# A change to a kernel

A Trainium2 kernel in raw Bass. Each change is traced through the code before it is run; then its result is given, and at the end why.

## The inputs

From the reference program:

~~~python
D_MODEL = 1024
BATCH = 1
SEQ = 128
DEPTH = 1
DEC_BATCH = 1
DEC_SEQ = 512
PAST_LEN = 128
GRID_W = 64
SSD_EXPAND = 2
SSD_D_INNER = SSD_EXPAND * D_MODEL
SSD_HEADDIM = 64
SSD_HEADS = SSD_D_INNER // SSD_HEADDIM
SSD_GROUPS = 8
D_STATE = 128
CONV_W = 5
CHUNK = 128
XBC_DIM = SSD_D_INNER + 2 * SSD_GROUPS * D_STATE
N_HEADS = 16
N_KV_HEADS = 4
HEAD_DIM = D_MODEL // N_HEADS
Q_BLOCK = 128
ROPE_THETA = 10000.0
N_KEYS = 128
N_EXPERTS = N_KEYS * N_KEYS
PEER_HEADS = 8
PEER_TOPK = 16
PEER_DQ = 256
TOK_BLOCK = 128
EPS = 1e-6
IN_SIZES = (SSD_D_INNER, XBC_DIM, SSD_HEADS, SSD_HEADS, N_HEADS * HEAD_DIM,
            N_KV_HEADS * HEAD_DIM, N_KV_HEADS * HEAD_DIM, D_MODEL, D_MODEL)
IN_DIM = SSD_D_INNER + XBC_DIM + 2 * SSD_HEADS + N_HEADS * HEAD_DIM + 2 * N_KV_HEADS * HEAD_DIM + 2 * D_MODEL
kernel_name = "hybrid_ssd_gqa_peer_diffusion_step"
~~~

The reference program's inputs, by name, type and shape:

~~~text
x_prompt: float32 [1, 128, 1024]
x_sample: float32 [1, 512, 1024]
cache_k: float32 [1, 1, 128, 4, 64]
cache_v: float32 [1, 1, 128, 4, 64]
state_ssm_fwd: float32 [1, 1, 32, 64, 128]
state_ssm_bwd: float32 [1, 1, 32, 64, 128]
c: float32 [1, 1024]
c_ctx: float32 [1024]
w_ada: float32 [1, 1024, 6144]
b_ada: float32 [1, 6144]
norm1_w: float32 [1, 1024]
norm2_w: float32 [1, 1024]
w_in: float32 [1, 1024, 9792]
conv_w: float32 [1, 5, 4096]
conv_b: float32 [1, 4096]
a_log_f: float32 [1, 32]
a_log_b: float32 [1, 32]
dt_bias_f: float32 [1, 32]
dt_bias_b: float32 [1, 32]
d_skip: float32 [1, 32]
ssd_norm_w: float32 [1, 2048]
w_ssd_out: float32 [1, 2048, 1024]
q_norm_w: float32 [1, 64]
k_norm_w: float32 [1, 64]
w_attn_out: float32 [1, 1024, 1024]
w_o: float32 [1, 1024, 1024]
w_pq: float32 [1, 1024, 2048]
peer_keys: float32 [1, 8, 2, 128, 128]
peer_u: float32 [1, 16384, 1024]
peer_v: float32 [1, 16384, 1024]
final_norm_w: float32 [1024]
~~~

## The kernel

This version passes the check below. Parts that the changes do not touch are left out, as marked.

~~~python
from contextlib import ExitStack
import concourse.bass as bass
from concourse import mybir
F32 = mybir.dt.float32
F32R = mybir.dt.float32r
U32 = mybir.dt.uint32
BF16 = mybir.dt.bfloat16
ALU = mybir.AluOpType
ACT = mybir.ActivationFunctionType
AX = mybir.AxisListType
P = 128
D = 1024
KD = D // P
# ... lines 14 to 23 left out
PH, TOPK, NKEYS = 8, 16, 128
SLOTS = PH * TOPK
NTS = 2
TS = NTS * P
TD = T - TS
# ... lines 29 to 60 left out
class Stream:
    def __init__(self, nc, K):
        self.nc, self.K = nc, K
    def load(self, sp, n, slot):
        K = self.K
# ... lines 66 to 69 left out
    def hi(self, act, n, slot, tensor_through=True):
        K = self.K
# ... lines 72 to 74 left out
        self.nc.scalar.activation(K.whi[slot][:, :], K.raw[slot][:, :], ACT.Copy).then_inc(K.w_hi_done, 1)
    def lo(self, dve, n, slot):
        K = self.K
        dve.wait_ge(K.w_hi_done, n + 1)
        self.nc.vector.tensor_tensor(K.wlo[slot][:, :], K.raw[slot][:, :], K.whi[slot][:, :].bitcast(F32),
                                     ALU.subtract).then_inc(K.w_lo_done, 1)
    def ready(self, pe, n):
        pe.wait_ge(self.K.w_lo_done, n + 1)
def mm3(nc, out, lhs, rhs, first, last):
    (lh, ll), (rh, rl) = lhs, rhs
    nc.tensor.matmul(out, lh, rh, start=first, stop=False)
    nc.tensor.matmul(out, lh, rl, start=False, stop=False)
    return nc.tensor.matmul(out, ll, rh, start=False, stop=last)
def phase_modulate(nc, K, ctx):
    S = Stream(nc, K)
    sem = K.phase_semaphores(ctx)
# ... lines 91 to 153 left out
    def _(act):
# ... lines 155 to 166 left out
        for t in range(NT):
            for h in range(2):
                act.wait_ge(xT_done, 2 * t + h + 1)
                nc.scalar.activation(xT[:, 4 * h:4 * h + 4, t * P:(t + 1) * P], ps_x[t % 3][h][:, :, :], ACT.Copy).then_inc(xT_ev, 1)
        act.wait_ge(ada_used, 2)
        nc.scalar.activation(row[:, :], ps_row[:, :], ACT.Copy).then_inc(row_done, 1)
        act.wait_ge(dtw_in, 16)
        act.wait_ge(xT_done, 2 * NT)
        nc.scalar.activation(dtwh[:, :], dtw[:, :], ACT.Copy).then_inc(dtw_hi, 1)
# ... lines 176 to 184 left out
        for h in range(2):
            nc.scalar.activation(dtT[0:64, h * TH:(h + 1) * TH], ps_dt[h][0:64, 0:TH], ACT.Copy).then_inc(dt_ev, 1)
        K.leave(act)
    @block.vector
    def _(dve):
        K.enter(dve)
        def split(kd):
# ... lines 192 to 194 left out
            nc.vector.tensor_tensor(K.hT[1][:, kd, :], xT[:, kd, :], K.hT[0][:, kd, :].bitcast(F32), ALU.subtract).then_inc(hlo_done, 1)
# ... lines 196 to 217 left out
        nc.vector.tensor_tensor(dtwl[:, :], dtw[:, :], dtwh[:, :].bitcast(F32), ALU.subtract).then_inc(dtw_lo, 1)
# ... lines 219 to 223 left out
    K.x_turned, K.ada_taken, K.steps_split, K.steps_moved, K.lows_done = xT_done, ada_used, dtw_lo, dt_ev, hlo_done
    K.steps_mm, K.masks_made = dt_mm, iota_done
    @block.tensor
    def _(pe):
# ... lines 228 to 261 left out
        for kd in range(KD):
# ... lines 263 to 268 left out
            for t in range(NT):
                tc = slice(t * P, (t + 1) * P)
                mm3(nc, K.bank[t][:, 0:UC], (K.hT[0][:, kd, tc], K.hT[1][:, kd, tc]), (wh[:, kd, :], wl[:, kd, :]), kd == 0, kd == KD - 1)
        pe.drain().then_inc(K.hilo_free, 1)
        K.leave(pe)
def phase_tokens(nc, K, ctx):
    S = Stream(nc, K)
    sem = K.phase_semaphores(ctx)
# ... lines 277 to 392 left out
    def _(act):
        K.enter(act)
        def square(i, t):
# ... lines 396 to 398 left out
            if i == 2:
                nc.scalar.activation(K.vals[:, t, :], ps[t][:, n:2 * UC], ACT.Copy).then_inc(v_done, 1)
# ... lines 401 to 405 left out
        def evacuate(g):
# ... lines 407 to 414 left out
            nc.scalar.activation(out, ps_t[n % 2][:, :, :], ACT.Copy).then_inc(tr_ev, 1)
# ... lines 416 to 423 left out
        for i in range(PAIRS):
# ... lines 425 to 437 left out
            if i == 0:
                act.wait_ge(ada_used, 2)
                nc.scalar.activation(row[:, :], ps_row[:, :], ACT.Copy).then_inc(row_ev, 1)
# ... lines 441 to 454 left out
    def _(dve):
# ... lines 456 to 462 left out
        def normed(i, t):
# ... lines 464 to 496 left out
            for f, (j, op) in enumerate(((0, ALU.subtract), (1, ALU.add))):
                link(nc.vector.tensor_tensor(t1[:, 0:n], a, tab(0, j), ALU.mult))
                link(nc.vector.tensor_tensor(t2[:, 0:n], b, tab(1, 1 - j), ALU.mult))
                last = nc.vector.tensor_tensor(qo[:, :, :, f, :], t1[:, 0:n], t2[:, 0:n], op)
# ... lines 501 to 562 left out
    def _(pe):
# ... lines 564 to 598 left out
        def unit(u):
# ... lines 600 to 602 left out
            for t in range(NT):
# ... lines 604 to 609 left out
                for kd in range(KD):
                    mm = mm3(nc, ps[t][:, s * UC:(s + 1) * UC], (K.hT[0][:, kd, tc], K.hT[1][:, kd, tc]),
# ... lines 612 to 646 left out
def phase_attention(nc, K, ctx):
    S = Stream(nc, K)
    sem = K.phase_semaphores(ctx)
# ... lines 650 to 661 left out
    KW = T
# ... lines 663 to 667 left out
    ps_s = ctx.enter_context(nc.psum_tensor("a_ps", [P, 2, 2 * 512], F32))
# ... lines 669 to 681 left out
    scores, scores0 = ps_s[:, :, 0:KW], ps_s[:, :, KW:KW + P]
# ... lines 683 to 776 left out
    def _(dve):
        K.enter(dve)
        dve.wait_ge(par_in, 32)
        def maxima(j):
            dve.wait_ge(sc_done, 2 * j + 2)
            ins = nc.vector.tensor_reduce(nmax[:, j, :, 0], scores, axis=AX.X, op=ALU.max, negate=True)
# ... lines 783 to 838 left out
        K.last_output = lambda dve: output(len(PARTS) - 1)
        K.last_convolution = last_convolution
        K.leave(dve)
    @block.scalar
    def _(act):
        K.enter(act)
        act.wait_ge(zero, 1)
        def exponentials(j, e):
# ... lines 847 to 849 left out
            ins = nc.scalar.activation(prob[j % 2][:, e, :], scores[:, e, :], ACT.Exp, bias=nb[:, j, e, 0:1], scale=SCALE,
# ... lines 851 to 855 left out
        def evacuate(j, e):
# ... lines 857 to 862 left out
            nc.scalar.activation(PT[i % 2][:, e, 0:4, at:at + P], ps_t[:, :, :], ACT.Copy)
            if first(j):
                nc.scalar.activation(PT0[:, e, :], first_turn, ACT.Copy)
            nc.scalar.activation(PT[i % 2][:, e, 4, at:at + P], last_turn, ACT.Copy).then_inc(ptev, 1)
        def conv_input(m):
# ... lines 868 to 872 left out
            nc.scalar.activation(cin[:, m % 2, PAD:PAD + P], ps_p[:, 0, 0:P], ACT.Copy)
            nc.scalar.activation(cin[:, m % 2, 2 * PAD + P:2 * PAD + TH], ps_p[:, 0, P:TH], ACT.Copy)
            nc.scalar.activation(cin[:, m % 2, 2 * PAD + TH:2 * PAD + T], ps_p[:, 1, 0:TH], ACT.Copy).then_inc(cin_done, 1)
# ... lines 876 to 891 left out
        K.last_silu = lambda act: silu(GROUPS - 1)
        K.leave(act)
    K.last_store, K.xc_out = (lambda sp: store_xc(sp, GROUPS - 1)), xc_out
    K.all_sums, K.outputs_copied = pv_done, oev
def phase_attn_out(nc, K, ctx):
    S = Stream(nc, K)
    sem = K.phase_semaphores(ctx)
# ... lines 899 to 944 left out
    def _(act):
        K.enter(act)
        for q in range(4):
# ... lines 948 to 950 left out
            nc.scalar.activation(oT[0][:, 2 * q:2 * q + 2, :], K.QT[:, 2 * q:2 * q + 2, :], ACT.Copy).then_inc(oh_done, 1)
        S.hi(act, U_AT + 1, 1)
        K.last_silu(act)
        for i in range(N_AT):
# ... lines 955 to 957 left out
            for b in range(4):
                nc.scalar.activation(yb[i % 2][:, b, :], ps[i % 2][b][:, :], ACT.Copy).then_inc(ev_done, 1)
# ... lines 960 to 963 left out
    def _(dve):
        K.enter(dve)
        for q in range(4):
# ... lines 967 to 969 left out
            nc.vector.tensor_tensor(oT[1][:, 2 * q:2 * q + 2, :], K.QT[:, 2 * q:2 * q + 2, :],
                                    oT[0][:, 2 * q:2 * q + 2, :].bitcast(F32), ALU.subtract).then_inc(ol_done, 1)
# ... lines 972 to 976 left out
    K.yb_evicted, K.yb_out = ev_done, out_done
def phase_ssd(nc, K, ctx):
    S = Stream(nc, K)
    sem = K.phase_semaphores(ctx)
# ... lines 981 to 1018 left out
    def per_head(ap, n):
        return ap.unsqueeze(len(ap.shape)).to_broadcast(list(ap.shape) + [n])
# ... lines 1021 to 1157 left out
    def _(pe):
# ... lines 1159 to 1208 left out
        def piece(u, i):
# ... lines 1210 to 1213 left out
            if s == 0:
# ... lines 1215 to 1217 left out
                for k in range(KD):
                    mm = mm3(nc, ps_z[:, :], (K.hT[0][:, k, tc], K.hT[1][:, k, tc]), (wh[:, k, :], wl[:, k, :]),
# ... lines 1220 to 1256 left out
    def _(act):
        K.enter(act)
        nc.scalar.activation(dAh[:, :, :], K.dtA[:, :, :], ACT.Copy).then_inc(dA_hi, 1)
        nc.scalar.activation(gtr[:, :], K.tri_gt[:, :], ACT.Copy).then_inc(masks_r, 1)
        nc.scalar.activation(ltr[:, :], K.tri_lt[:, :], ACT.Copy).then_inc(masks_r, 1)
        act.wait_ge(dA_lo, 1)
        def token_major(a):
# ... lines 1264 to 1268 left out
            nc.scalar.activation(xb[g % 2][:, c, :], ps_tr, ACT.Copy).then_inc(xb_done, 1)
        def chunk_states(a):
# ... lines 1271 to 1278 left out
            nc.scalar.activation(st[:, ORDER[k]], ps_st[:, :, :], ACT.Copy).then_inc(st_done, 1)
        def backward_rT(b):
            g, c = b // NT, b % NT
            for r, part in ((0, dAh[:, :, :].bitcast(F32)), (1, K.dtA)):
                for h in range(HPG):
                    at = 4 * g + HEADS + h
                    ins = nc.scalar.activation(rT[:, 1, r, h, :], K.tri_ge[:, :], ACT.Copy, scale=part[:, c, at:at + 1])
# ... lines 1286 to 1291 left out
        def evacuate(u, i):
            if u % 2 == 0:
# ... lines 1294 to 1300 left out
                nc.scalar.activation(z[:, i, :], ps_z[:, :], ACT.Copy).then_inc(z_copied, 1)
# ... lines 1302 to 1305 left out
            elif i % 2:
# ... lines 1307 to 1310 left out
                nc.scalar.activation(gst[n % 2][:, :, :], ps_g[:, :, 0:TH], ACT.Copy).then_inc(g_copied, 1)
# ... lines 1312 to 1340 left out
    def _(dve):
        K.enter(dve)
        dve.wait_ge(dA_hi, 1)
        nc.vector.tensor_tensor(K.dtA[:, :, :], K.dtA[:, :, :], dAh[:, :, :].bitcast(F32), ALU.subtract).then_inc(dA_lo, 1)
# ... lines 1345 to 1409 left out
def phase_ssd_out(nc, K, ctx):
    S = Stream(nc, K)
    sem = K.phase_semaphores(ctx)
# ... lines 1413 to 1417 left out
    K.merged_hi_last = sb("o_mhl", [P, 2, T], F32R)
# ... lines 1419 to 1424 left out
    K.merged_hi = sb("o_mh", [P, 6, T], F32R)
# ... lines 1426 to 1543 left out
    def _(act):
        K.enter(act)
        def high(k):
            for b in range(2):
                act.wait_ge(tr_done, 2 * k + b + 1)
                nc.scalar.activation(K.yT[0][:, k, columns(b)], tr_bank(k, b)[:, 0:width(b)], ACT.Copy, scale=wc[:, k:k + 1]).then_inc(hi_done, 1)
        def merged_high(c):
            act.wait_ge(added, c + 1)
            nc.scalar.activation(merged_high_of(c), K.merged[:, 2 * c:2 * c + 2, :], ACT.Copy).then_inc(mh, 1)
# ... lines 1553 to 1555 left out
        for t in range(NT):
            nc.scalar.activation(diag[:, t, :], K.ident[:, :], ACT.Copy, scale=ss[:, t:t + 1]).then_inc(diag_done, 1)
# ... lines 1558 to 1560 left out
        for h in range(2):
            nc.scalar.activation(rrow[:, h * TH:(h + 1) * TH], ps[1][2 + h][:, 0:TH], ACT.Copy).then_inc(row_done, 1)
# ... lines 1563 to 1581 left out
    def _(dve):
        K.enter(dve)
        def low(k):
            for b in range(2):
                dve.wait_ge(hi_done, 2 * k + b + 1)
                nc.vector.scalar_tensor_tensor(K.yT[1][:, k, columns(b)], tr_bank(k, b)[:, 0:width(b)], wc[:, k:k + 1],
                                               K.yT[0][:, k, columns(b)].bitcast(F32), ALU.mult, ALU.subtract).then_inc(lo_done, 1)
        def merged_low(c):
            dve.wait_ge(mh, c + 1)
            nc.vector.tensor_tensor(K.merged_lo[:, 2 * c:2 * c + 2, :], K.merged[:, 2 * c:2 * c + 2, :],
                                    merged_high_of(c).bitcast(F32), ALU.subtract).then_inc(ml, 1)
# ... lines 1593 to 1598 left out
        for k in range(NK):
            low(k)
# ... lines 1601 to 1624 left out
    K.all_products, K.merged_split = mm_done, ml
def phase_mix_out(nc, K, ctx):
    S = Stream(nc, K)
    sem = K.phase_semaphores(ctx)
# ... lines 1629 to 1637 left out
    hf = lambda t: hfS[t] if t < NTS else K.h32[:, :, (t - NTS) * P:(t - NTS + 1) * P]
# ... lines 1639 to 1667 left out
    def _(pe):
# ... lines 1669 to 1678 left out
        for n in range(U_O, U_PQ):
# ... lines 1680 to 1682 left out
            def product(t, k):
                tc = slice(t * P, (t + 1) * P)
                return mm3(nc, ps[t][:, s * UC:(s + 1) * UC], (high(k)[:, tc], K.merged_lo[:, k, tc]),
# ... lines 1686 to 1727 left out
        for t in range(NT):
            squares(t)
            root(t)
            if t:
                modulated(t - 1)
            if t == 3:
                S.hi(act, U_PQ + 1, 1)
        modulated(NT - 1)
        K.leave(act)
    @block.vector
    def _(dve):
        K.enter(dve)
        def residual(i, t):
            n = NT * i + t
            dve.wait_ge(mm_done, n + 1)
            cols = slice(i * 512, (i + 1) * 512)
            if n:
                dve.wait_ge(res, n)
            nc.vector.tensor_tensor(tmp, ps[t][:, :], g1[:, group(t), cols], ALU.mult).then_inc(scaled, 1)
            dve.wait_ge(scaled, n + 1)
            nc.vector.tensor_tensor(x[:, t, cols], x[:, t, cols], tmp, ALU.add).then_inc(res, 1)
        def normed(t):
            dve.wait_ge(sq_done, t + 1)
            nc.vector.tensor_scalar(ss[:, t:t + 1], ss[:, t:t + 1], 1.0 / D, EPS, ALU.mult, ALU.add).then_inc(ms_done, 1)
            dve.wait_ge(rt_done, t + 1)
            nc.vector.reciprocal(ss[:, t:t + 1], ss[:, t:t + 1]).then_inc(r_done, 1)
            dve.wait_ge(r_done, t + 1)
            if t >= 2:
                dve.wait_ge(tr_done, 2 * (t - 1))
            nc.vector.tensor_scalar(xn[t % 2], x[:, t, :], ss[:, t:t + 1], None, ALU.mult).then_inc(xn_done, 1)
        def split(t):
            dve.wait_ge(hf_done, KD * (t + 1))
            part = K.h2S if t < NTS else K.h2D
            tc = slice(t * P, (t + 1) * P) if t < NTS else slice((t - NTS) * P, (t - NTS + 1) * P)
            nc.vector.tensor_copy(part[0][:, :, tc], hf(t)).then_inc(hh, 1)
            dve.wait_ge(hh, t + 1)
            nc.vector.tensor_tensor(part[1][:, :, tc], hf(t), part[0][:, :, tc].bitcast(F32), ALU.subtract).then_inc(hl, 1)
        dve.wait_ge(x_in, 48)
        for t in range(NT):
            residual(0, t)
        S.lo(dve, U_O + 2, 0)
        S.lo(dve, U_O + 3, 1)
        residual(1, 0)
        for t in range(NT + 1):
            if t < NT:
                normed(t)
            if t + 1 < NT:
                residual(1, t + 1)
            if t == 0:
                S.lo(dve, U_PQ, 0)
            if t == 4:
                S.lo(dve, U_PQ + 1, 1)
            if t:
                split(t - 1)
        K.leave(dve)
def phase_route(nc, K, ctx):
    S = Stream(nc, K)
    sem = K.phase_semaphores(ctx)
    sb = lambda n, s, d=F32: ctx.enter_context(nc.sbuf_tensor(n, s, d))
    LOW = -3.0e38
    keys = sb("r_keys", [P, 2 * PH, NKEYS])
    q = [sb(f"r_q{i}", [P, 2, T]) for i in range(2)]
    sc = [sb(f"r_sc{i}", [P, NT, 2, NKEYS]) for i in range(2)]
    v16 = sb("r_v16", [P, NT, 2, TOPK]); i16 = sb("r_i16", [P, NT, 2, TOPK], U32); f16 = sb("r_f16", [P, NT, 2, TOPK], BF16)
    NC = 64
    cand = sb("r_cand", [P, NT, NC])
    bv = sb("r_bv", [P, NT, TOPK])
    ki = sb("r_ki", [P, 3, NT, TOPK], U32); kf = sb("r_kf", [P, 3, NT * TOPK])
    ka = sb("r_ka", [P, 3, NT * TOPK]); kp = sb("r_kp", [P, 2, NT * TOPK]); kc = sb("r_kc", [P, 2, NT, TOPK], BF16)
    name = sb("r_name", [P, 2, TOPK]); names = sb("r_names", [P, 2, TOPK, TOPK], BF16)
    eq = sb("r_eq", [P, 2, NT, TOPK, TOPK], BF16)
    fr = sb("r_fr", [P, 2, NT, TOPK, TOPK], BF16); f_done = sem("r_f_done"); fr_done = sem("r_fr_done"); bs = sb("r_bs", [P, NT, TOPK]); be = sb("r_be", [P, NT, TOPK])
    sm = sb("r_sm", [P, NT])
    slots = sb("r_slots", [P, 3, NT, SLOTS])
    PART = (slice(0, TS), slice(TS, T))
    BLOCKS = [(0, 1, 3, 8), (24, 4, 4, 4), (40, 8, 8, 1), (48, 0, 1, 16)]
    ps_S = ctx.enter_context(nc.psum_tensor("r_psS", [P, 2, TS], F32))
    ps_D = [ctx.enter_context(nc.psum_tensor(f"r_psD{m}", [P, TD], F32)) for m in range(2)]
    ps = [ps_S[:, 0, :], ps_D[0][:, :], ps_S[:, 1, :], ps_D[1][:, :]]
    ps_k = [ctx.enter_context(nc.psum_tensor(f"r_pk{i}", [P, 2, 2, NKEYS], F32)) for i in range(3)]
# ... lines 1808 to 1815 stand in the diff
    k_in = sem("r_k_in"); mm_done = sem("r_mm"); q_done = sem("r_q_done"); sc_mm = sem("r_sc_mm"); sc_done = sem("r_sc_done")
    x_eq = sem("r_x_eq"); x_mul = sem("r_x_mul"); x_sum = sem("r_x_sum"); x_done = sem("r_x_done")
    LOOKED_UP = PH - 1; named = sem("r_named")
    chain = sem("r_chain"); top_done = sem("r_top"); sub_done = sem("r_sub"); be_done = sem("r_be_done"); slot_done = sem("r_slot")
    tr_done = sem("r_tr"); ev_done = sem("r_ev")
    def load_early(queue, i):
        queue.dma_start(ur[i % 2][:, :, :].rearrange("p k c -> p (k c)"), K.u_early[i // 2, i % 2]).then_inc(u_in[i % 2], 16)
    block = K.block
    @block.sync
    def _(sp):
        K.enter(sp)
        sp.dma_start(keys[:, :, :], K.keys_t).then_inc(k_in, 16)
        for i in range(2):
            load_early(sp, i)
        for n in range(U_PQ + 3, U_PQ + 3 + PH):
            S.load(sp, n, n % 2)
        K.leave(sp)
# ... lines 1833 to 1839 stand in the diff
            nc.gpsimd.tensor_tensor(found, found, fr[:, :, :, :, :].rearrange("p c t e k -> p (c t) (e k)"), ALU.mult).then_inc(x_mul, 1)
            pool.wait_ge(x_mul, h + 1)
            for i, n in enumerate((8 * TOPK, 4 * TOPK, 2 * TOPK)):
                nc.gpsimd.tensor_tensor(found[:, :, 0:n], found[:, :, 0:n], found[:, :, n:2 * n], ALU.add).then_inc(x_sum, 1)
                pool.wait_ge(x_sum, 3 * h + i + 1)
            pair = found.rearrange("p (c t) n -> p c t n", c=2)
# ... lines 1846 to 1851 stand in the diff
    def _(pe):
        K.enter(pe)
        def queries(h, s):
            S.ready(pe, h + U_PQ)
            if not (isinstance(h, int) and h == 0):
                pe.wait_ge(q_done, 4 * h)
            wh, wl = (w[s][:, :].rearrange("p (k c) -> p k c", k=KD) for w in (K.whi, K.wlo))
            for m in range(2):
                for k in range(KD):
                    cols = slice(m * P, (m + 1) * P)
                    for lhs, r, first, last in ((wh, 0, k == 0, False), (wh, 1, False, False), (wl, 0, False, k == KD - 1)):
                        for h, part in enumerate((K.h2S, K.h2D)):
                            mm = nc.tensor.matmul(ps[2 * m + h], lhs[:, k, cols], part[r][:, k, :], start=first, stop=last)
            mm.then_inc(mm_done, 1)
        def scores(h, s):
            pe.wait_ge(q_done, 4 * h + 4)
            if not (isinstance(h, int) and h == 0):
                pe.wait_ge(sc_done, 3 * h)
            for t in range(NT):
                for c in range(2):
                    mm = nc.tensor.matmul(ps_k[t // 2][:, t % 2, c, :], q[s][:, c, t * P:(t + 1) * P],
                                          keys[:, bass.ds(2 * h + c, 1), :].rearrange("p o k -> p (o k)"), start=True, stop=True)
# ... lines 1874 to 1893 stand in the diff
        pe.wait_ge(slot_done, PH)
        pe.wait_ge(u_ev, HALVES)
        for t in range(NTD):
            if t:
                pe.wait_ge(ev_done, t)
            for r in range(3):
                mm = nc.tensor.transpose(ps_t[:, r, :], slots[:, r, NTS + t, :], K.ident[:, :])
            mm.then_inc(tr_done, 1)
        K.leave(pe)
    @block.scalar
    def _(act):
        K.enter(act)
        def copies(h, s):
            act.wait_ge(mm_done, h + 1)
            act.sem_inc(K.hilo_free, 1)
            if not (isinstance(h, int) and h < 2):
                act.wait_ge(sc_mm, h - 1)
            for m in range(2):
                for a in range(2):
                    nc.scalar.activation(q[s][:, m, PART[a]], ps[2 * m + a], ACT.Copy).then_inc(q_done, 1)
        def score_copies(h, s):
            act.wait_ge(sc_mm, h + 1)
            if not (isinstance(h, int) and h < 2):
                act.wait_ge(top_done, h - 1)
            for b in range(3):
                n = 2 if b < 2 else 1
                nc.scalar.activation(sc[s][:, 2 * b:2 * b + n, :, :], ps_k[b][:, 0:n, :, :], ACT.Copy).then_inc(sc_done, 1)
        def replicas(h):
            act.wait_ge(f_done, h + 1)
            if h:
                act.wait_ge(x_mul, h)
            for c in range(2):
                nc.scalar.activation(fr[:, c, :, :, :], f16[:, :, c, :].unsqueeze(3).to_broadcast([P, NT, TOPK, TOPK]), ACT.Copy).then_inc(fr_done, 1)
# ... lines 1927 to 1956 stand in the diff
        for t in range(NTD):
            act.wait_ge(tr_done, t + 1)
            nc.scalar.activation(K.slotsT[:, :, t * P:(t + 1) * P], ps_t[:, :, :], ACT.Copy).then_inc(ev_done, 1)
        K.leave(act)
    @block.vector
    def _(dve):
        K.enter(dve)
        done = [0]
        def stage(instructions):
            for ins in instructions:
                done[0] += 1
                ins.then_inc(chain, 1)
            dve.wait_ge(chain, done[0])
        def top16(rows):
            stage(nc.vector.max(best[:, 0:8], values) for values, best, _ in rows)
            stage(nc.vector.max_index(index[:, 0:8], best[:, 0:8], values) for values, best, index in rows)
            stage(nc.vector.match_replace(out=values, in_to_replace=best[:, 0:8], in_values=values, imm_value=LOW)
                  for values, best, _ in rows)
            stage(nc.vector.max(best[:, 8:16], values) for values, best, _ in rows)
            stage(nc.vector.max_index(index[:, 8:16], best[:, 8:16], values) for values, best, index in rows)
        def search(h, s):
            dve.wait_ge(sc_done, 3 * h + 3)
            top16([(sc[s][:, t, c, :], v16[:, t, c, :], i16[:, t, c, :]) for t in range(NT) for c in range(2)])
            for at, a0, na, nb in BLOCKS:
                ins = nc.vector.tensor_tensor(cand[:, :, at:at + na * nb].rearrange("p t (a b) -> p t a b", a=na),
                                              v16[:, :, 0, a0:a0 + na].unsqueeze(3).to_broadcast([P, NT, na, nb]),
                                              v16[:, :, 1, 0:nb].unsqueeze(2).to_broadcast([P, NT, na, nb]), ALU.add)
            ins.then_inc(top_done, 1)
            if h:
                weights(h - 1)
                dve.wait_ge(fr_done, 2 * h)
            nc.vector.tensor_copy(f16[:, :, :, :], i16[:, :, :, :]).then_inc(f_done, 1)
            S.lo(dve, h + U_PQ + 2, h % 2)
            dve.wait_ge(top_done, h + 1)
            top16([(cand[:, t], bv[:, t, :], ki[:, 2, t, :]) for t in range(NT)])
            nc.vector.tensor_tensor(bs[:, :, :], bv[:, :, :], bv[:, :, 0:1].to_broadcast([P, NT, TOPK]), ALU.subtract).then_inc(sub_done, 1)
            stage([nc.vector.tensor_scalar(ki[:, 0], ki[:, 2], 3, None, ALU.logical_shift_right),
                   nc.vector.tensor_scalar(ki[:, 1], ki[:, 2], 2, None, ALU.logical_shift_right)])
            stage([nc.vector.tensor_copy(kf[:, :, :], ki[:, :, :, :].rearrange("p c t k -> p c (t k)"))])
            stage([nc.vector.tensor_scalar(ka[:, 0], kf[:, 0], 3.0, None, ALU.min),
                   nc.vector.tensor_scalar(ka[:, 1], kf[:, 1], 10.0, 6.0, ALU.min, ALU.max),
                   nc.vector.tensor_scalar(ka[:, 2], kf[:, 2], 48.0, 40.0, ALU.min, ALU.max)])
            stage([nc.vector.tensor_tensor(kp[:, 0], ka[:, 1], ka[:, 2], ALU.add),
                   nc.vector.scalar_tensor_tensor(kp[:, 1], ka[:, 1], 4.0, ka[:, 2], ALU.mult, ALU.add)])
            kcf = kc[:, :, :, :].rearrange("p c t k -> p c (t k)")
            stage([nc.vector.tensor_tensor(kcf[:, 0], kp[:, 0], ka[:, 0], ALU.add),
                   nc.vector.scalar_tensor_tensor(kp[:, 1], ka[:, 0], 8.0, kp[:, 1], ALU.mult, ALU.add)])
            stage([nc.vector.tensor_tensor(kcf[:, 1], kp[:, 1], kf[:, 2], ALU.subtract)])
            if h == 0:
                dve.wait_ge(named, 1)
            if h:
                dve.wait_ge(x_done, h)
            for c in range(2):
                nc.vector.tensor_tensor(eq[:, c, :, :, :], kc[:, c, :, :].unsqueeze(2).to_broadcast([P, NT, TOPK, TOPK]),
                                        names[:, c, :, :].unsqueeze(1).to_broadcast([P, NT, TOPK, TOPK]), ALU.is_equal).then_inc(x_eq, 1)
        def look_up(h):
            slot = slice(TOPK * h, TOPK * (h + 1))
            dve.wait_ge(x_eq, 2 * h + 2)
            dve.wait_ge(fr_done, 2 * h + 2)
            found = eq[:, :, :, :, :].rearrange("p c t e k -> p (c t) (e k)")
            stage([nc.vector.tensor_tensor(found, found, fr[:, :, :, :, :].rearrange("p c t e k -> p (c t) (e k)"), ALU.mult)])
            for n in (8 * TOPK, 4 * TOPK, 2 * TOPK):
                stage([nc.vector.tensor_tensor(found[:, :, 0:n], found[:, :, 0:n], found[:, :, n:2 * n], ALU.add)])
            pair = found.rearrange("p (c t) n -> p c t n", c=2)
            stage([nc.vector.tensor_tensor(slots[:, 0:2, :, slot], pair[:, :, :, 0:TOPK], pair[:, :, :, TOPK:2 * TOPK], ALU.add)])
        def weights(h):
            slot = slice(TOPK * h, TOPK * (h + 1))
            dve.wait_ge(be_done, h + 1)
            stage([nc.vector.tensor_reduce(sm[:, :], be[:, :, :], axis=AX.X, op=ALU.add)])
            stage([nc.vector.reciprocal(sm[:, :], sm[:, :])])
            nc.vector.tensor_tensor(slots[:, 2, :, slot], be[:, :, :], sm[:, :].unsqueeze(2).to_broadcast([P, NT, TOPK]),
                                    ALU.mult).then_inc(slot_done, 1)
            dve.wait_ge(slot_done, h + 1)
        stage([nc.vector.tensor_copy(name[:, 0, 0:1], K.iota[:, 61:62]),
               nc.vector.tensor_copy(name[:, 0, 1:TOPK], K.iota[:, 46:61]),
               nc.vector.tensor_scalar(name[:, 1, :], K.iota[:, 0:TOPK], -1.0, 64.0, ALU.mult, ALU.add)])
        nc.vector.tensor_copy(names[:, :, :, :], name[:, :, :].unsqueeze(3).to_broadcast([P, 2, TOPK, TOPK])).then_inc(named, 1)
        for h in range(PH):
            search(h, h % 2)
        look_up(PH - 1)
        weights(PH - 1)
# ... lines 2038 to 2041 left out
def phase_gates(nc, K, ctx):
    sem = K.phase_semaphores(ctx)
# ... lines 2044 to 2047 left out
    hots = [sb("e_hot", [P, Q, P])] + [v.rearrange("p (q c) -> p q c", q=Q) for v in
            [K.ysum[:, i, :] for i in range(2)] + [K.h32[:, :, :].rearrange("p k t -> p (k t)")[:, i * D:(i + 1) * D] for i in range(3)]]
# ... lines 2050 to 2058 left out
    K.ae_in = sem("p_ae_in"); K.ve_in = [sem("p_ve_in0"), sem("p_ve_in1")]
    K.gate_products, K.gates_copied, K.rows_copied, K.last_gates = mm_done, ev_done, row_done, stage[(BLOCKS - 1) % 2]
# ... lines 2061 to 2124 left out
    def _(act):
        K.enter(act)
        nc.scalar.activation(identr[:, :], K.ident[:, :], ACT.Copy).then_inc(id_done, 1)
        for g in range(ALL):
            if g < NTS:
                act.wait_ge(row_mm, g + 1)
                for i in range(2):
                    nc.scalar.activation(K.hrow[:, g, i * 512:(i + 1) * 512].rearrange("p (k c) -> p k c", k=4), ps_h[i][:, :, :], ACT.Copy).then_inc(row_done, 1)
# ... lines 2133 to 2135 left out
            for h in range(2):
                act.wait_ge(mm_done, 2 * g + h + 1)
                at = Q * i + Q // 2 * h
                nc.scalar.activation(stage[b % 2][:, :, at:at + Q // 2].rearrange("p i t -> p t i"),
                                     ps[g % 2][h][:, :, :], ACT.Copy).then_inc(ev_done, 1)
        K.leave(act)
def phase_experts(nc, K, ctx):
    sem = K.phase_semaphores(ctx)
# ... lines 2144 to 2150 left out
    FIRST = [sum(COUNT[:r]) for r in range(R)]
# ... lines 2152 to 2272 left out
    def _(pe):
        K.enter(pe)
        def hidden(r):
# ... lines 2276 to 2278 left out
            for m in range(2):
                if r:
                    pe.wait_ge(a_done, 2 * r + (m - 1))
                for k in range(KD):
                    cols = slice(m * P, (m + 1) * P)
                    nc.tensor.matmul(ps_a[m][:, :], wh[:, k, cols], K.h2D[0][:, k, :], start=k == 0, stop=False)
                    nc.tensor.matmul(ps_a[m][:, :], wh[:, k, cols], K.h2D[1][:, k, :], start=False, stop=False)
                    mm = nc.tensor.matmul(ps_a[m][:, :], wl[:, k, cols], K.h2D[0][:, k, :], start=False, stop=k == KD - 1)
# ... lines 2287 to 2323 left out
    def _(act):
        K.enter(act)
        def split_hi(unit):
            slot = slot_of(unit)
            act.wait_ge(K.w_loaded[slot], (unit - slot + 2) * 8)
            nc.scalar.activation(K.whi[slot][:, :], K.raw[slot][:, :], ACT.Copy).then_inc(K.w_hi_done, 1)
# ... lines 2330 to 2335 left out
        def w_hi(r):
# ... lines 2337 to 2339 left out
            nc.scalar.activation(Wh[r % 2][:, :, :], A[:, :, :], ACT.Copy).then_inc(wh_done, 1)
# ... lines 2341 to 2372 left out
    def _(dve):
# ... lines 2374 to 2377 left out
        def split_lo(unit):
            slot = slot_of(unit)
            dve.wait_ge(K.w_hi_done, unit + 1)
            nc.vector.tensor_tensor(K.wlo[slot][:, :], K.raw[slot][:, :], K.whi[slot][:, :].bitcast(F32),
                                    ALU.subtract).then_inc(K.w_lo_done, 1)
# ... lines 2383 to 2394 left out
        def w_lo(r):
# ... lines 2396 to 2398 left out
            nc.vector.tensor_tensor(Wl[r % 2][:, :, :], A[:, :, :], Wh[r % 2][:, :, :].bitcast(F32), ALU.subtract).then_inc(wl_done, 1)
# ... lines 2400 to 2491 left out
def run_phase(nc, K, phase, begins=True, ends=True):
    if begins:
        K.new_ctx, K.new_sems, K.phases_left = ExitStack(), [], K.phases_run
# ... lines 2495 to 2497 left out
        def sem(name):
            sems.append(sem_ctx.enter_context(nc.semaphore(name)))
            return sems[-1]
# ... lines 2501 to 2511 left out
    K.phase_semaphores, K.clear_previous, K.enter, K.leave = phase_semaphores, clear_previous, enter, leave
# ... lines 2513 to 2516 left out
        K.previous_ctx, K.previous_sems = K.new_ctx, K.new_sems
def build(nc, K):
    ctx = ExitStack()
    with ctx:
        sb = lambda n, s, d=F32: ctx.enter_context(nc.sbuf_tensor(n, s, d))
        sem = lambda n: ctx.enter_context(nc.semaphore(n))
        K.raw = [sb(f"w_raw{i}", [P, 8 * UC]) for i in range(2)]
        K.whi = [sb(f"w_hi{i}", [P, 8 * UC], F32R) for i in range(2)]
        K.wlo = [sb(f"w_lo{i}", [P, 8 * UC], F32R) for i in range(2)]
        K.w_loaded = [sem("w_loaded0"), sem("w_loaded1")]
        K.previous_ctx, K.previous_sems = ExitStack(), []
        K.left, K.phases_run = sem("phases_left"), 0
        K.block = ctx.enter_context(nc.Block())
        K.w_hi_done, K.w_lo_done, K.hilo_free = (sem(n) for n in ("w_hi_done", "w_lo_done", "hilo_free"))
        K.ident, K.ones, K.iota = sb("ident", [P, P]), sb("ones", [P, P]), sb("iota", [P, P])
        K.tri_le, K.tri_gt, K.tri_ge, K.tri_lt = (sb(n, [P, P]) for n in ("tri_le", "tri_gt", "tri_ge", "tri_lt"))
        K.mul1, K.add1, K.mul2, K.add2 = (sb(n, [P, KD, 2]) for n in ("mul1", "add1", "mul2", "add2"))
        K.silu_c = sb("silu_c", [P, KD, 2])
        K.ssq = sb("ssd_ssq", [P, NT, GROUPS])
        K.dt, K.dtA = sb("dt", [P, NT, 64]), sb("dtA", [P, NT, 64])
        K.decay = sb("decay", [P, 6, NT * HEADS])
# ... lines 2538 to 2553 left out
        K.so_free = sem("so_free")
        with ExitStack() as m:
            K.merged = m.enter_context(nc.sbuf_tensor("merged", [P, KD, T], F32))
        K.merged_lo = sb("merged_lo", [P, KD, T], F32R)
# ... lines 2558 to 2560 left out
        K.h2D = [sb(f"h2D{i}", [P, KD, TD], F32R) for i in range(2)]
        flat = K.merged[:, :, :].rearrange("p k t -> p (k t)")
        K.hrow, K.ysum = (flat[:, i * NTS * D:(i + 1) * NTS * D].rearrange("p (t d) -> p t d", t=NTS) for i in range(2))
        K.sidx, K.sgate = (flat[:, 4 * D + i * NTS * SLOTS:4 * D + (i + 1) * NTS * SLOTS].bitcast(d).rearrange("p (t s) -> p t s", t=NTS)
                           for i, d in enumerate((U32, F32)))
        K.g_out = [sem("g_out0"), sem("g_out1")]
        K.gathered = [sem(f"gathered{b}") for b in range(RING)]
        with ExitStack() as s:
            v_at = nc.sbuf_base
            K.h2S = [s.enter_context(nc.sbuf_tensor(f"h2S{i}", [P, KD, TS], F32R)) for i in range(2)]
            K.h32 = s.enter_context(nc.sbuf_tensor("h32", [P, KD, TD], F32))
# ... lines 2572 to 2577 left out
        run_phase(nc, K, phase_experts, begins=False)
# ... lines 2579 to 2582 left out
def kernel(**inputs):
# ... lines 2584 to 2598 left out
    u_early = u[list(EARLY)].reshape(len(EARLY), P, 8, 2, P).transpose(0, 3, 1, 2, 4).reshape(len(EARLY), 2, P, D)
    v_early = v[list(EARLY)]
# ... lines 2601 to 2629 left out
    K = Shared()
# ... lines 2631 to 2638 left out
        setattr(K, name, nc.dram_tensor(name, shape, F32, kind="Internal").ap())
# ... lines 2640 to 2645 left out
~~~

## The check

Each version is built for the chip and then run in the instruction-level simulator with its race detector on. The run must end, and the outputs must be finite and agree with the reference within bounds. A version can fail by a data race, a semaphore race, a deadlock, NaN or inf, wrong values, a read of memory that it has not written, or a refusal by the build. The simulator fills memory that was never written with NaN and refuses most reads of bytes that still belong to an earlier tile. The race detector takes semaphore waits and drains, with what follows from them, as order. Queue order serves between TensorE's matmuls and transposes, except in the row-tile case below; on another engine it does not order a compute instruction's write after an earlier compute instruction's read, whatever the distance. It also counts as data races, when nothing orders them, two engines on one PSUM bank and 32-partition quadrant, reads included; two matmuls from different row tiles of one tiling mode into one bank and quadrant; and two Pool instructions in which different Q7 cores both read or both write the same 16 partitions, the cores being counted from each operand's start partition. A wait on an engine's compute instruction covers its earlier compute instructions. Most reads of SBUF or PSUM bytes last written under another tensor's name are refused, padding included.

## Change 1, to the kernel above

~~~diff
--- before.py
+++ after.py
@@ -1808,8 +1808,13 @@
     ps_u = [ctx.enter_context(nc.psum_tensor(f"r_pu{m}", [P, TD], F32)) for m in range(2)]
     ps_t = ps_u[1][:, :].rearrange("p (r c) -> p r c", r=3)
     HALVES = 2 * len(EARLY)
-    beside = lambda h: range(h - 1, h) if h else range(0)
-    LATE = range(PH - 1, HALVES)
+    HELD = (1, 1, 1, 2, 1, 2, 2, 2)
+    behind_queries = lambda h: range(sum(HELD[:h]), sum(HELD[:h]) + 1)
+    behind_scores = lambda h: range(sum(HELD[:h]) + 1, sum(HELD[:h + 1]))
+    LATE = range(sum(HELD), HALVES)
+    low = K.merged_lo[:, :, :].rearrange("p k t -> p (k t)")
+    uh, ul = ([low[:, (2 * r + m) * KD * P:(2 * r + m + 1) * KD * P].rearrange("p (k c) -> p k c", k=KD) for m in range(2)] for r in range(2))
+    uh_done = sem("r_uh_done"); ul_done = sem("r_ul_done")
     ur = [sb(f"r_ur{m}", [P, KD, P]) for m in range(2)]
     ua = [sb(f"r_ua{m}", [P, TD]) for m in range(2)]
     u_in = [sem("r_u_in0"), sem("r_u_in1")]; u_mm = sem("r_u_mm"); u_ev = sem("r_u_ev"); a_out = [sem("r_a_out0"), sem("r_a_out1")]
@@ -1833,7 +1838,17 @@
     @block.gpsimd
     def _(pool):
         K.enter(pool)
+        def early_lo(i):
+            m = i % 2
+            pool.wait_ge(uh_done, i + 1)
+            if i >= 2:
+                pool.wait_ge(u_mm, i - 1)
+            nc.gpsimd.tensor_tensor(ul[m], ur[m][:, :, :], uh[m].bitcast(F32), ALU.subtract).then_inc(ul_done, 1)
+        for i in behind_queries(0):
+            early_lo(i)
         for h in range(LOOKED_UP):
+            for i in list(behind_scores(h)) + list(behind_queries(h + 1)):
+                early_lo(i)
             pool.wait_ge(x_eq, 2 * h + 2)
             pool.wait_ge(fr_done, 2 * h + 2)
             found = eq[:, :, :, :, :].rearrange("p c t e k -> p (c t) (e k)")
@@ -1846,6 +1861,8 @@
             nc.gpsimd.tensor_tensor(slots[:, 0:2, :, TOPK * h:TOPK * (h + 1)], pair[:, :, :, 0:TOPK], pair[:, :, :, TOPK:2 * TOPK],
                                     ALU.add).then_inc(x_done, 1)
             pool.wait_ge(x_done, h + 1)
+        for i in list(behind_scores(PH - 1)) + list(LATE):
+            early_lo(i)
         K.clear_previous(pool)
         K.leave(pool)
     @block.tensor
@@ -1874,20 +1891,21 @@
             mm.then_inc(sc_mm, 1)
         def early_hidden(i):
             m = i % 2
-            pe.wait_ge(u_in[m], 16 * (i // 2 + 1))
+            pe.wait_ge(ul_done, i + 1)
             if i >= 2:
                 pe.wait_ge(u_ev, i - 1)
             for k in range(KD):
-                mm = nc.tensor.matmul(ps_u[m][:, :], ur[m][:, k, :], K.h32[:, k, :], start=k == 0, stop=k == KD - 1)
+                mm = mm3(nc, ps_u[m][:, :], (uh[m][:, k, :], ul[m][:, k, :]), (K.h2D[0][:, k, :], K.h2D[1][:, k, :]), k == 0, k == KD - 1)
             mm.then_inc(u_mm, 1)
-        queries(0, 0)
-        pe.wait_ge(k_in, 16)
-        scores(0, 0)
-        for h in range(1, PH):
+        for h in range(PH):
             queries(h, h % 2)
-            for i in beside(h):
+            for i in behind_queries(h):
                 early_hidden(i)
+            if h == 0:
+                pe.wait_ge(k_in, 16)
             scores(h, h % 2)
+            for i in behind_scores(h):
+                early_hidden(i)
         for i in LATE:
             early_hidden(i)
         pe.wait_ge(x_done, LOOKED_UP)
@@ -1927,30 +1945,45 @@
         def gate_exp(h):
             act.wait_ge(sub_done, h + 1)
             nc.scalar.activation(be[:, :, :], bs[:, :, :], ACT.Exp).then_inc(be_done, 1)
+        def early_hi(i):
+            m = i % 2
+            act.wait_ge(u_in[m], 16 * (i // 2 + 1))
+            if i >= 2:
+                act.wait_ge(u_mm, i - 1)
+            nc.scalar.activation(uh[m], ur[m][:, :, :], ACT.Copy).then_inc(uh_done, 1)
         def early_gelu(i):
             m = i % 2
             act.wait_ge(u_mm, i + 1)
             if i + 2 < HALVES:
+                act.wait_ge(ul_done, i + 1)
                 load_early(act, i + 2)
             if i >= 2:
                 act.wait_ge(a_out[m], 16 * (i // 2))
             nc.scalar.activation(ua[m][:, :], ps_u[m][:, :], ACT.Gelu_apprx_tanh).then_inc(u_ev, 1)
             act.wait_ge(u_ev, i + 1)
             act.dma_start(K.a_dram[i // 2, m], ua[m][:, :]).then_inc(a_out[m], 16)
+        early_hi(0)
+        early_hi(1)
         for h in range(PH):
             copies(h, h % 2)
-            for i in beside(h):
+            for i in behind_queries(h):
                 early_gelu(i)
             score_copies(h, h % 2)
             S.hi(act, h + (U_PQ + 2), h % 2)
             if h:
                 replicas(h - 1)
                 gate_exp(h - 1)
+            for i in behind_scores(h):
+                early_gelu(i)
+            for i in range(sum(HELD[:h]), sum(HELD[:h + 1])):
+                early_hi(i + 2)
         for i in LATE:
             early_gelu(i)
-            if i - LATE[0] == 2:
+            if i + 2 < HALVES:
+                early_hi(i + 2)
+            if i - LATE[0] == 0:
                 replicas(PH - 1)
-            if i - LATE[0] == 3:
+            if i - LATE[0] == 1:
                 gate_exp(PH - 1)
         for m in range(2):
             act.wait_ge(a_out[m], 16 * len(EARLY))
~~~

### Trace

1. The diff, in order.
- The index sets change: HELD, behind_queries, behind_scores and LATE replace beside. Views uh[0..1] and ul[0..1] are cut from K.merged_lo, with semaphores uh_done and ul_done.
- Pool gains early_lo(i): it reads ur and uh, and writes ul.
- PE's early_hidden waits on ul_done and uses mm3 on uh/ul with h2D, instead of ur with h32. The loop is rewritten.
- ACT gains early_hi(i), which turns ur into uh. early_gelu gains a ul_done wait before the reload. The positions of replicas(7) and gate_exp(7) move.

2. Index sets. The prefix sums of HELD are 0,1,2,3,5,6,8,10,12. behind_queries gives 0,1,2,3,5,6,8,10 for h=0..7. behind_scores gives 4 at h=3, 7 at h=5, 9 at h=6 and 11 at h=7. Each of 0..11 occurs once, in rising order, and LATE starts at 12. Pool's order is 0; 1; 2; 3; 4,5; 6; 7,8; 9,10; then 11 and LATE. Every queue uses rising i, so counts of i+1 name the right instruction.

3. Bounds of the views. merged_lo has KD*T elements per partition. Five 128-token tiles (`ps_k` gives 2+2+1) make T=640, so there are 5120. The four views end at 4*8*128 = 4096, which is inside. `K.sidx` and `K.sgate` are views of `K.merged` starting at 4*D = 4096. merged is allocated in an ExitStack that closes before merged_lo, so the two share their place. Do the views overwrite index data? They stop exactly at 4096, so no.

4. Is old merged_lo data still being read when ACT writes uh[0]? In the mix phase PE reads `K.merged_lo[:, k, tc]`. DVE's residual waits mm_done for every product, and normed waits the ACT squares. ACT's modulated(NT-1) follows DVE's xn and therefore the chain behind the last residual. ACT reaches early_hi(0) after all of it. Pool writes ul[0] only after uh_done>=1, so it inherits that order. The merged values themselves were already split in the SSD output phase.

5. What of the next phase, where hots use K.ysum (elements 2048..4095, the ul bytes) and hrow covers uh? Its writes come after K.enter, whose lines are left out. hots also used K.h32, which the old early_hidden read on PE to the end of its phase, so the same boundary was already relied on. Within this phase the ending chain also helps: PE waits `u_ev, HALVES` before its transposes, and ACT takes tr_done before leaving.

6. Buffer reuse, at i=2, m=0. `load_early(act, i + 2)` in early_gelu(0) overwrites ur[0]. Its readers are early_hi(0) and early_lo(0). ul_done>=1 covers Pool, and Pool waited uh_done>=1, which covers ACT's read. early_hi(2) overwrites uh[0] after u_mm>=1, so hidden(0) is done, and hidden(0) waited ul_done>=1, so early_lo(0) has read. early_lo(2) overwrites ul[0] after u_mm>=1. Middle trip i=7: load by gelu(5) after ul_done>=6; hi(7) waits u_mm>=6; lo(7) the same. All are exact.

7. Data arrival. hi(0) and hi(1) wait u_in[m]>=16, from the sync loads; hi(2) waits u_in[0]>=32, issued by ACT's gelu(0) before it. Each load in a slot is issued after the preceding value was waited by ACT, so two DMAs never fill one count. PE no longer waits u_in, but ul_done>=i+1 implies uh_done>=i+1 and therefore the landing. ACT's loads may be out of issue order among slots, yet each slot has its own semaphore.

8. PSUM. ps_u[m] is rewritten by hidden(i) after u_ev>=i-1, as required for i>=2. ps_S, two ps_D, three ps_k and two ps_u occupy eight banks, so PE in ps_u[1] and ACT in ps_u[0] do not meet. The mm3 group is open alone in its bank: start only at the first k, stop at the last, 384 columns of 512. The transposes in ps_u[1] still wait all u_ev.

9. Operand legality. Pool touches only SBUF: ur, the F32 view of uh, and ul in F32R. The Trainium skill bars GPSIMD from PSUM, and rates it slow but usable for a two-input elementwise instruction. All Pool operands start at partition 0, so the cores coincide. PE now sees F32R on both sides: uh and ul rounded by ACT and Pool writes, and h2D split by `split(t)` for t>=2. h2D has TD columns, matching ps_u. No SBUF tensor is added.

10. Deadlock, first trips. ACT does hi(0), hi(1), then copies(0) on PE's queries(0). Pool lo(0), PE hidden(0), ACT gelu(0), then scores(0) on k_in. ACT takes score_copies(0), S.hi and hi(2), with u_mm>=1 met. Pool runs lo(1) before lookup(0), so hidden(1) and gelu(1) at h=1 do not need lookup(0). replicas(0) then follows on ACT and frees lookup(0), then lo(2) for h=2.

11. Middle, h=3. ACT: copies(3), gelu(3), score_copies(3), replicas(2), gate_exp(2), gelu(4). gelu(4) needs lo(4), which stands on Pool after lookup(2). lookup(2) needs fr_done>=6 from replicas(2), earlier on ACT, and x_eq>=6 from search(2), which needs x_done>=2 only. The next item, lo(5), needs hi(5), issued after gelu(4); hi(5) needs u_mm>=4. Then hidden(5) at h=4 needs lo(5), standing before lookup(3), while replicas(3) is behind gelu(5). It resolves.

12. h=6: Pool does lo(9), lo(10), lookup(6). hi(10) comes at the end of h=6 after gelu(9), with u_mm>=9. h=7: gelu(10), replicas(6), gate_exp(6), gelu(11). lo(11) follows lookup(6), which replicas(6) feeds. Search(7) needs fr_done>=14, be_done>=7 and x_done>=7, all available before LATE. hi(12) and hi(13) need loads from gelu(10) and gelu(11).

13. Those two loads are guarded by `i + 2 < HALVES`, while hi(12) and hi(13) are not guarded. EARLY is left out. The old `i - LATE[0] == 3` requires HALVES over 10, hence at least 12; the new offset 1 requires at least 14. A value of 12 would hang ACT. No printed line shows such a value, and the offsets fit 14 or more. In LATE, gelu(12) waits ul_done>=13 from lo(12), on hi(12); then hi(14), replicas(7), which needs x_mul>=7 and f_done>=8, and gate_exp(7) one later. No circle appears.

14. Values. uh+ul reproduces the weights to the three-product scheme used by the queries, and h2D is the same activation that h32 held. clear_previous stays after all Pool work in the phase.

15. Weighing. The unprinted EARLY length and phase boundary are the residual risks. The riskiest new access is early_hi's rewrite of uh while Pool or PE may still read it; `act.wait_ge(u_mm, i - 1)` closes it, since hidden follows ul_done. The forecast is a pass.

Verdict before the run: it passes the check (chance of passing: 82 in 100).

### Result

The version passed the check. It also gave the right result on a Trainium2 chip.

## Why change 1 passed

A near version deadlocked:

~~~text
DeadlockException: Deadlock detected!
simulate(): machine quiescent with 13 timeline(s) still parked — deadlock:
  Core 0: PL waits for ACT, ACT waits for PE, PE waits for PL.
  Core 0: PL is stuck at I-14586 (TensorTensor, kernel.py:1855): r_fr_done (Sem133) is 4 and must be >= 6. ACT I-16153 (Activation, kernel.py:1944) would add 1, but comes 9 instructions after I-16139, where ACT is stuck; 11 more instructions would add to it.
  Core 0: ACT is stuck at I-16139 (EventSemaphore, just before kernel.py:1827): r_u_mm (Sem128) is 4 and must be >= 5. PE I-15287 (Matmult, kernel.py:87) would add 1, but comes 24 instructions after I-15263, where PE is stuck; 11 more instructions would add to it.
[cut]
~~~

From that version to this one:

~~~diff
--- before.py
+++ after.py
@@ -1971,11 +1971,11 @@
             score_copies(h, h % 2)
             S.hi(act, h + (U_PQ + 2), h % 2)
+            if h:
+                replicas(h - 1)
+                gate_exp(h - 1)
             for i in behind_scores(h):
                 early_gelu(i)
             for i in range(sum(HELD[:h]), sum(HELD[:h + 1])):
                 early_hi(i + 2)
-            if h:
-                replicas(h - 1)
-                gate_exp(h - 1)
         for i in LATE:
             early_gelu(i)
~~~

The easiest place to break is h=3, the first trip where `behind_scores(h)` is not empty: it holds index 4. The Pool queue places `early_lo(4)` after the lookup of h=2, because its loop runs `list(behind_scores(h)) + list(behind_queries(h + 1))` at the head of trip 3. That lookup waits `pool.wait_ge(fr_done, 2 * h + 2)`, that is 6, which only `replicas(2)` completes. On ACT, trip 3 issues `replicas(h - 1)` before `early_gelu(4)`, so Pool is released, `ul_done` reaches 5, PE runs `early_hidden(4)`, and `u_mm` reaches 5 for ACT.

The near version put `replicas(h - 1)` after the gelus of `behind_scores(h)`. Its message shows exactly this circle: Pool stuck with `r_fr_done` at 4 and needing 6, ACT stuck with `r_u_mm` at 4 and needing 5, and PE waiting for Pool; PE's own semaphore is cut, but the code makes it likely `pe.wait_ge(ul_done, i + 1)` for i=4.

The deciding rule comes from the code: each queue issues in order, so the instruction that frees a wait must not stand behind one that depends on that wait. The reuse of `ur`, `uh` and `ul` is held separately by the waits on `ul_done` and `u_mm`.

The trace in hindsight. The forecast was right. Step 11 decided it: it placed `replicas(2)` ahead of gelu(4) on ACT and lo(4) behind lookup(2) on Pool.

Step 11 is false in "needs x_done>=2 only": search(2) also waits `sc_done` 9, `be_done` 2, `fr_done` 4 and others, all supplied earlier. Step 13 states "gelu(12) waits ul_done>=13" as an unconditional fact, but that wait stands under `if i + 2 < HALVES`: with HALVES at 14 gelu(12) would wait `u_mm` 13 and then `a_out[0]` 96, but not `ul_done`.

Steps 4, 5 and 13 rested on left-out lines: the mix-phase ACT body, the phase entry and the length of EARLY. The passing run settles that HALVES is not 12, and showed no fault at either boundary.

To carry over. When a new stage on a second engine is interleaved with an existing handshake, check on the first trip with an extra item that the existing producer is issued before any wait that depends on the new stage standing behind that handshake.
